# A change to a kernel

A Trainium2 kernel in raw Bass. Each change is traced through the code before it is run; then its result is given, and at the end why.

## The inputs

From the reference program:

~~~python
D_MODEL = 1024
BATCH = 1
SEQ = 512
DEPTH = 2
CHUNK = 64
N_MIXERS = 2
HEAD_SIZE = 64
N_HEADS = D_MODEL // HEAD_SIZE
D_FF = 4 * D_MODEL
CONV_WIDTH = 3
D_DECAY_LORA = 64
D_AAA_LORA = 64
D_MV_LORA = 32
D_GATE_LORA = 160
N_CONV_LAYERS = (DEPTH + 1) // 2
N_RWKV_LAYERS = DEPTH // 2
N_VRES = max(N_RWKV_LAYERS - 1, 0)
N_MOD = 6
NORM_EPS = 1e-6
GN_EPS = 64e-5
N_A_LAYERS = DEPTH // 2
N_B_LAYERS = DEPTH - N_A_LAYERS
GDN_HEADS = 8
GDN_DK = 128
GDN_DV = 128
GDN_KDIM = GDN_HEADS * GDN_DK
GDN_VDIM = GDN_HEADS * GDN_DV
QKV_DIM = 2 * GDN_KDIM + GDN_VDIM
GDN_PROJ_DIM = QKV_DIM + GDN_VDIM + 2 * GDN_HEADS
CONV_WIDTH_2 = 4
SB_HEADS = 8
SB_DH = D_MODEL // SB_HEADS
SB_DIM = SB_HEADS * SB_DH
Q_BLOCK = 128
D_FF_2 = -(-8 * D_MODEL // (3 * 256)) * 256
EPS = 1e-6
_drawn_inputs = setup_inputs
def setup_inputs(seed=0):
    out = dict(first_inputs(seed))
    for name, value in second_inputs(seed + 1).items():
        if name != "x":
            out[name + "_2"] = value
    return out
def setup_inputs(seed=0):
    import zlib
    import numpy as np
    out = dict(_drawn_inputs(seed))
    spreads = {}
    factors = {'rw_w1': 8.0,
     'rw_w2': 8.0,
     'rw_a0': 7.363,
     'rw_a1': 7.137,
     'rw_a2': 7.176,
     'rw_k_k': 2.97,
     'rw_ln_w': 7.011,
     'rw_ln_b': 8.0,
     'attn_norm_2': 5.245,
     'ffn_norm_2': 5.213,
     'gdn_o_gain_2': 8.0,
     'kv_norm_2': 24.507,
     'k_gain_2': 24.186,
     'sb_q_gain_2': 23.656}
    for name, (base, spread) in spreads.items():
        noise = np.random.default_rng([zlib.crc32(name.encode()), seed]).standard_normal(out[name].shape)
        drawn = base * np.exp(spread * noise) if base else spread * noise
        out[name] = __import__('jax').numpy.asarray(drawn.astype(out[name].dtype))
    for name, factor in factors.items():
        out[name] = (out[name] * factor).astype(out[name].dtype)
    return out
~~~

## The kernel

This version passes the check below. Parts that the changes do not touch are left out, as marked.

~~~python
from contextlib import ExitStack
import numpy as np
import concourse.bass as bass
from concourse import mybir
from concourse.alu_op_type import AluOpType as ALU
F32 = mybir.dt.float32
F32R = mybir.dt.float32r
ACT = mybir.ActivationFunctionType
SCRATCH = 4096
P = 128
T = 512
KT = 8
D = 1024
COLS = {}
def _cols():
    at = 0
# ... lines 17 to 91 left out
        self.handle, self.n, self.value, self.final = handle, 0, {}, False
    def up(self, *step):
        self.n += 1
        if not self.final and step in self.value:
            raise ValueError(f"{self.handle.name} {step} counted twice")
        if self.final and self.value.get(step) != self.n:
            raise ValueError(f"{self.handle.name} {step} counted otherwise")
        self.value[step] = self.n
        return self.handle, 1
    def at(self, *step):
        return self.handle, (self.value[step] if self.final else 1)
# ... lines 103 to 106 left out
    def use(self, key, tally, *step, hold=False):
        while self.n % len(self.tiles) in self.held:
            self.n += 1
        i = self.n % len(self.tiles)
        self.n += 1
        if hold:
            self.held.add(i)
        if key in self.turn:
            raise ValueError(f"{key} planned twice")
        self.turn[key] = (i, self.last[i], tally)
        self.last[i] = (tally, step)
    def let_go(self, key):
        self.held.discard(self.turn[key][0])
    def tile(self, key):
        return self.tiles[self.turn[key][0]]
    def free(self, key):
        _, last, tally = self.turn[key]
        return last[0].at(*last[1]) if last else (tally.handle, 0)
class Nothing:
    def then_inc(self, sem, n):
        return self
# ... lines 128 to 134 left out
    def wait_ge(self, sem, value):
        pass
# ... lines 137 to 139 left out
    def wait_ge(self, sem, value):
        if self.reached.get(sem.name, 0) < value:
            self.reached[sem.name] = value
            self.e.wait_ge(sem, value)
# ... lines 144 to 147 left out
class Scalar(Engine):
    def __init__(self, e):
        super().__init__(e)
        self.activation, self.table = e.activation, e.preload_act_table_set
# ... lines 152 to 162 left out
def build(nc, x, cols, crow, tab, w, lo2, out):
    ctx = ExitStack()
    with ctx:
        at = [SCRATCH + 128]
# ... lines 167 to 172 left out
        X = place("X", [P, KT, T], F32)
# ... lines 174 to 189 left out
        RST = place("RST", [P, T], F32)
        ACC = place("ACC", [P, T], F32)
        TMP = place("TMP", [P, 2, T], F32)
        SM = place("SM", [P, 64], F32)
        row_at = at[0]
        CROW = place("CROW", [P, D], F32)
        assert at[0] <= 229368, at[0]
        W0 = place("W0", [P, 16, D], F32, ar_at)
# ... lines 198 to 206 left out
        def eps_col(v):
            a, _ = TAB["eps"]
            return TB[:, a + EPS[v]:a + EPS[v] + 1]
        def tb(name, rows=slice(0, P)):
            a, n = TAB[name]
            return TB[rows, a:a + n]
# ... lines 213 to 215 left out
        PS = [ctx.enter_context(nc.psum_tensor(f"ps{i}", [P, 512], F32)) for i in range(8)]
# ... lines 217 to 227 left out
        mm, norm_mm = tally("dense_summed"), tally("norm_summed")
        scan_mm, gdn_mm, att_mm = tally("scan_summed"), tally("gdn_summed"), tally("att_summed")
        hi, half, out_act = tally("weight_high"), tally("input_high"), tally("out_activated")
        norm_act, square = tally("norm_activated"), tally("squared")
        scan_act, gdn_act, att_act = tally("scan_activated"), tally("gdn_activated"), tally("att_activated")
        lo, ada = tally("weight_low"), tally("modulation_summed")
        norm_vec, out_vec, res = tally("norm_vector"), tally("out_vector"), tally("residual_added")
# ... lines 235 to 239 left out
        chunk = [pos for pos, (name, _) in enumerate(sched) if name != "ada"]
        number = {sched[pos]: j for j, pos in enumerate(chunk)}
# ... lines 242 to 245 left out
        J = {"conv_in": runs("cin", 0, 12), "conv_out": runs("cout", 0, 4), "r": runs("rkv", 0, 4),
             "k": runs("rkv", 4, 4), "v": runs("rkv", 8, 4), "wo": runs("wo", 0, 4), "ab": runs("gab", 0, 1),
# ... lines 248 to 258 left out
        for tag, js in J.items():
            for n, j in enumerate(js):
# ... lines 261 to 278 left out
        big, sml, tmp = Ring(PS[0:4]), Ring(PS[4:8]), Ring([TMP[:, 0, :], TMP[:, 1, :]])
# ... lines 280 to 300 left out
        def vector_low(e, j, part=0, parts=1):
# ... lines 302 to 304 left out
            cut = slice(n * part // parts, n * (part + 1) // parts)
# ... lines 306 to 308 left out
            if part == parts - 1:
# ... lines 310 to 323 left out
        def vector_scale(e, pos):
# ... lines 325 to 327 left out
            for c, n, tag in ((P, 1, "W"), (P + 64, 4, "A")):
                a = COLS["mu"][0] + 8 * n
                part = tile[:, :, c:c + 64]
                e.tensor_tensor(part, part, CC[:, a:a + 8][:, :, None].broadcast_to((P, KT, 64)),
# ... lines 332 to 339 left out
        def modulation(e, f, tile, before):
# ... lines 341 to 343 left out
            e.tensor_tensor_reduce(out=ADA[:, 2 * d:2 * d + 2, :], in0=tile, in1=CROW[:, :].rearrange("p (a b) -> p a b", a=2),
                                   scale=1.0, scalar=col("ada_b", f), op0=ALU.mult, op1=ALU.add,
# ... lines 346 to 351 left out
        def vector_gain(e, tag, g0, layer, which, s):
            a = 48 * layer + 8 * which
            g = COLS["norm_g"][0] + g0
            e.wait_ge(s_cols, 16)
            e.wait_ge(*ada.at(a + 7))
            e.scalar_tensor_tensor(out=SM[:, s:s + 8], in0=MOD[:, a:a + 8], scalar=1.0, in1=CC[:, g:g + 8],
                                   op0=ALU.add, op1=ALU.mult).then_inc(*norm_vec.up(tag, "gain"))
        def plan_squares(tag):
            for k in range(1, KT):
                plan_square(tag, k)
        def plan_square(tag, k):
            if k == KT - 1 and tag != "final":
                tmp.use(("square", tag, k), norm_mm, tag)
            else:
                tmp.use(("square", tag, k), sumsq, tag, k)
        def squares_of(tag):
# ... lines 368 to 373 stand in the diff
                if t == "attn0":
                    scale = SM[:, 56 + k:57 + k]
                    e.wait_ge(*norm_vec.at("both", "root"))
                if k:
                    e.wait_ge(*tmp.free(("square", t, k)))
                e.activation(tmp.tile(("square", t, k)) if k else sums_of(t)[:, :], X[:, k, :], ACT.Square,
                             scale=scale).then_inc(*square.up(t, k))
        def pool_squares(e, tag):
            for k in range(1, KT):
                for t in squares_of(tag):
                    if k == KT - 1 and t != "final":
                        continue
                    e.wait_ge(*square.at(t, k))
                    if k > 1:
                        e.wait_ge(*sumsq.at(t, k - 1))
                    e.tensor_tensor(sums_of(t)[:, :], sums_of(t)[:, :], tmp.tile(("square", t, k)),
                                    ALU.add).then_inc(*sumsq.up(t, k))
        def scalar_both(e):
            g = CC[:, COLS["final_g"][0]:COLS["final_g"][0] + 8]
            e.wait_ge(*norm_vec.at("both", "v"))
            e.activation(SM[:, 48:56], SM[:, 56:64], ACT.Ln).then_inc(*norm_act.up("both", "ln"))
            e.wait_ge(*norm_act.at("both", "ln"))
            e.activation(SM[:, 48:56], SM[:, 48:56], ACT.Exp, scale=-0.5).then_inc(*norm_act.up("both", "exp"))
        def vector_both(e):
            a, b = COLS["final_g"][0], COLS["attn_norm"][0]
            g, v, r, t = CC[:, a:a + 8], SM[:, 56:64], SM[:, 48:56], SM[:, 16:24]
            e.wait_ge(s_cols, 16)
            e.tensor_tensor(v, g, g, ALU.mult).then_inc(*norm_vec.up("both", "g2"))
            e.wait_ge(*norm_vec.at("both", "g2"))
            e.tensor_scalar(v, v, 1e-6, None, ALU.add).then_inc(*norm_vec.up("both", "v"))
            yield
            e.wait_ge(*norm_act.at("both", "exp"))
            e.tensor_tensor(t, r, r, ALU.mult).then_inc(*norm_vec.up("both", "r2"))
            e.wait_ge(*norm_vec.at("both", "r2"))
            e.tensor_tensor(t, t, v, ALU.mult).then_inc(*norm_vec.up("both", "r"))
            e.wait_ge(*norm_vec.at("both", "r"))
            e.tensor_scalar(t, t, -0.5, 1.5, ALU.mult, ALU.add).then_inc(*norm_vec.up("both", "s"))
            e.wait_ge(*norm_vec.at("both", "s"))
            e.tensor_tensor(t, t, r, ALU.mult).then_inc(*norm_vec.up("both", "rstd"))
            e.wait_ge(*norm_vec.at("both", "rstd"))
            e.tensor_tensor(v, v, t, ALU.mult).then_inc(*norm_vec.up("both", "root"))
# ... lines 415 to 426 stand in the diff
                e.wait_ge(*square.at(tag, 7))
                o = e.matmul(sml.tile(("rms", tag))[:, :], tb("ones"), tmp.tile(("square", tag, 7)), start=False,
                             stop=True)
            o.then_inc(*norm_mm.up(tag))
        def scalar_rsqrt(e, into, ps, scale, eps, step, *key):
            n = into.shape[0]
            e.activation(into, ps, ACT.Ln, scale=scale, bias=eps_col(eps)[0:n]).then_inc(*step.up(*key, "ln"))
            e.wait_ge(*step.at(*key, "ln"))
            e.activation(into, into, ACT.Exp, scale=-0.5).then_inc(*step.up(*key, "exp"))
        def vector_rsqrt(e, into, also, ps, scale, eps, step, *key):
            e.scalar_tensor_tensor(out=also, in0=ps, scalar=eps / scale, in1=into, op0=ALU.add,
                                   op1=ALU.mult).then_inc(*step.up(*key, "r"))
            e.wait_ge(*step.at(*key, "r"))
            e.scalar_tensor_tensor(out=also, in0=also, scalar=-0.5 * scale, in1=into, op0=ALU.mult,
                                   op1=ALU.mult).then_inc(*step.up(*key, "s"))
            e.wait_ge(*step.at(*key, "s"))
# ... lines 443 to 452 stand in the diff
                                ALU.add).then_inc(*norm_vec.up(tag, "eps"))
            e.wait_ge(*tmp.free(("rms", tag)))
            vector_rsqrt(e, RST[:, :], tmp.tile(("rms", tag)), sml.tile(("rms", tag))[:, :], 1.0 / D, eps,
                         norm_vec, tag)
        def plan_split(tag):
            for k in range(KT):
                tmp.use(("split", tag, k), norm_vec, tag, "lo", k)
        def vector_split(e, tag, gcol, bcol, of=None, ks=range(KT)):
            def low(k):
                e.wait_ge(*half.at(tag, k))
                t = tmp.tile(("split", tag, k))
                if bcol:
                    e.scalar_tensor_tensor(out=HL[:, k, :], in0=t, scalar=bcol(k), in1=HH[:, k, :].bitcast(F32),
                                           op0=ALU.add, op1=ALU.subtract).then_inc(*norm_vec.up(tag, "lo", k))
                else:
                    e.tensor_tensor(HL[:, k, :], t, HH[:, k, :].bitcast(F32),
# ... lines 469 to 471 left out
            for k in ks:
                e.wait_ge(*tmp.free(("split", tag, k)))
                e.scalar_tensor_tensor(out=tmp.tile(("split", tag, k)), in0=X[:, k, :], scalar=gcol(k),
                                       in1=RST[:, :], op0=ALU.mult,
# ... lines 476 to 481 left out
        def scalar_split(e, tag, bcol, free, of=None, ks=range(KT)):
            if free and not of:
                e.wait_ge(*mm.at(*free))
            for k in ks:
# ... lines 486 to 488 left out
                e.activation(HH[:, k, :], tmp.tile(("split", tag, k)), ACT.Identity,
                             bias=bcol(k) if bcol else 0.0).then_inc(*half.up(tag, k))
        def split_high(tag):
            return lambda k: half.at(tag, k)
        def split_low(tag):
            return lambda k: norm_vec.at(tag, "lo", k)
        def tensor_group(e, tag, n, group, k, H, L, high, low, ring=None):
# ... lines 496 to 505 left out
            for m in group:
                ps, cs = ring.tile((tag, m)), slice(P * (m - first), P * (m - first) + P)
                e.matmul(ps[:, :], wh[:, k, cs], H[:, k, :], start=(k == 0), stop=False)
                e.matmul(ps[:, :], wl[:, k, cs], H[:, k, :], start=False, stop=False)
            if n == 0:
                e.wait_ge(*low(k))
            for m in group:
                ps, cs = ring.tile((tag, m)), slice(P * (m - first), P * (m - first) + P)
                o = e.matmul(ps[:, :], wh[:, k, cs], L[:, k, :], start=False, stop=(k == kt - 1))
# ... lines 515 to 518 left out
        def tensor_dense(e, tag, H, L, high, low, after=None, hooked=True, begun=(0,), norm=None, first=0):
            for n, j in enumerate(J[tag]):
                if n < first:
                    continue
# ... lines 523 to 525 left out
                for group in ([tiles] if n == 0 else [[m] for m in tiles]):
                    for k in range(begun[n] if n < len(begun) else 0, kt):
                        if norm and n == 0 and k == kt - 1:
                            tensor_rms(e, norm)
# ... lines 530 to 532 left out
                            after(m)
        def plan_residual(tag, squares):
            for n, j in enumerate(J[tag]):
                plan_take(j)
                per = shape(j)[2] // P
                for m in range(n * per, n * per + per):
                    big.use((tag, m), res, tag, m)
                    for t in squares_of(squares) if squares and m else ():
                        plan_square(t, m)
        def vector_residual(e, tag, gcol, layer, which, then=None):
            for m, ks in residual_turns(tag, then):
                if m % (8 // len(J[tag])) == 0:
                    vector_take(e, ("take", J[tag][m * len(J[tag]) // 8]))
                for k in ks[0]:
                    vector_low_input(e, then, k)
                ps = big.tile((tag, m))
# ... lines 549 to 556 stand in the diff
                    vector_low_input(e, then, k)
        def vector_low_input(e, tag, k):
            e.wait_ge(*half.at(tag, k))
            e.scalar_tensor_tensor(out=HL[:, k, :], in0=X[:, k, :], scalar=UNSCALED[tag](k),
                                   in1=HH[:, k, :].bitcast(F32), op0=ALU.mult,
                                   op1=ALU.subtract).then_inc(*norm_vec.up(tag, "lo", k))
        UNSCALED = {"ffn0": lambda k: col("ffn_norm", k), "ffn1": lambda k: col("ffn_norm", 8 + k),
                    "kv": lambda k: col("kv_norm", k), "attn1": lambda k: col("attn_norm", 8 + k)}
        def residual_turns(tag, then):
            for m in range(8):
                if not then:
                    yield m, ((), ())
                elif tag in ("gout", "so"):
                    yield m, (range(7), (7,)) if m == 7 else ((), ())
                else:
                    yield m, ((), (m,))
        def scalar_residual(e, tag, squares, then=None, before=None):
            for m, ks in residual_turns(tag, then):
                if m % (8 // len(J[tag])) == 0:
# ... lines 576 to 581 stand in the diff
                    scalar_square(e, squares, m)
                for k in ks[1]:
                    scalar_high_input(e, then, k, mm.at(*before) if before else mm.at(tag, 7))
        def scalar_high_input(e, tag, k, free):
            e.wait_ge(*free)
            e.activation(HH[:, k, :], X[:, k, :], ACT.Identity, scale=UNSCALED[tag](k)).then_inc(*half.up(tag, k))
        def plan_conv():
            plan_rms("conv")
            for k in range(3):
                sml.use(("shift", k), norm_act, "shift", k)
            plan_split("conv")
            for n, j in enumerate(J["conv_in"]):
                plan_take(j)
                for m in (2 * n, 2 * n + 1):
                    if m % 6 in (0, 2):
                        big.use(("conv_in", m), out_act, "conv_in", m)
# ... lines 598 to 602 left out
            plan_residual("conv_out", "mlp0")
        def conv_ring(m):
            return sml if m in (4, 5) else big
# ... lines 606 to 609 left out
        def tensor_shift(e, k):
            e.wait_ge(s_ad[k], 32)
            e.wait_ge(*sml.free(("shift", k)))
            for q in range(KT):
                o = e.matmul(sml.tile(("shift", k))[:, 0:1], W0[:, k, P * q:P * q + P], CSIL[:, q:q + 1],
                             start=(q == 0), stop=(q == KT - 1))
            o.then_inc(*norm_mm.up("shift", k))
        def tensor_conv(e):
            e.wait_ge(s_tab, 16)
            e.wait_ge(*sml.free(("rms", "conv")))
            e.wait_ge(*norm_vec.at("conv", "sum", KT - 1))
            e.matmul(sml.tile(("rms", "conv"))[:, :], tb("ones"), ACC[:, :], start=True,
                     stop=True).then_inc(*norm_mm.up("conv"))
            e.wait_ge(*norm_act.at("silu columns"))
# ... lines 624 to 633 left out
            tensor_dense(e, "conv_out", GH, GL, conv_high, conv_low)
        def first_shift(k):
            return norm_act.at("shift", k) if k < 3 else ada.at(k)
        def scalar_conv(e):
            for k in range(KT):
                e.wait_ge(s_x[k // 2], 16)
                e.activation(HX[:, k, :] if k else ACC[:, :], X[:, k, :], ACT.Square).then_inc(*square.up("conv", k))
            e.wait_ge(s_row, 16)
            e.activation(CROW[:, :], CROW[:, :], ACT.Silu).then_inc(*norm_act.up("silu"))
            e.wait_ge(s_cols, 16)
            c0 = COLS["c"][0]
            e.activation(CSIL, CC[:, c0:c0 + KT], ACT.Silu).then_inc(*norm_act.up("silu columns"))
            scalar_rms(e, "conv")
            scalar_high(e, 0)
            for k in range(KT):
                g = col("norm_g", k)
                e.wait_ge(*ada.at(KT + k))
                e.activation(SM[:, 8 + k:9 + k], MOD[:, 8 + k:9 + k], ACT.Identity, scale=g,
                             bias=g).then_inc(*norm_act.up("gain", k))
                if k < 3:
                    e.wait_ge(*norm_mm.at("shift", k))
                    e.activation(MOD[:, k:k + 1], sml.tile(("shift", k))[:, 0:1], ACT.Identity,
                                 bias=col("ada_b", k)).then_inc(*norm_act.up("shift", k))
                e.wait_ge(*first_shift(k))
                e.wait_ge(*norm_vec.at("conv", "t", k))
                e.activation(HH[:, k, :], tmp.tile(("split", "conv", k)), ACT.Identity,
                             bias=modcol(0, 0, k)).then_inc(*half.up("conv", k))
# ... lines 661 to 664 left out
            for n, j in enumerate(J["conv_in"]):
                scalar_take(e, ("take", j))
                for m in (2 * n, 2 * n + 1):
# ... lines 668 to 673 left out
                    elif m % 6 in (4, 5):
                        e.wait_ge(*out_vec.at("y", m))
                        e.wait_ge(*norm_mm.at("shift", 2))
                        e.wait_ge(*ada.at(KT - 1))
                        e.activation(GH[:, k, :], CV[:, m % 2, :], ACT.Identity).then_inc(*out_act.up("conv_hi", k))
            scalar_residual(e, "conv_out", "mlp0")
        def vector_first(e, f):
            e.wait_ge(*norm_act.at("silu"))
# ... lines 682 to 684 left out
        def vector_first_low(e, k):
            e.wait_ge(*half.at("conv", k))
# ... lines 687 to 690 left out
        def vector_conv(e):
            for k in range(1, KT):
                e.wait_ge(*square.at("conv", k))
# ... lines 694 to 700 left out
            for k in range(KT):
                e.wait_ge(*tmp.free(("split", "conv", k)))
                e.wait_ge(*norm_act.at("gain", k))
                e.scalar_tensor_tensor(out=tmp.tile(("split", "conv", k)), in0=X[:, k, :], scalar=SM[:, 8 + k:9 + k],
                                       in1=RST[:, :], op0=ALU.mult,
# ... lines 706 to 718 left out
            for n, j in enumerate(J["conv_in"]):
# ... lines 720 to 749 left out
            vector_residual(e, "conv_out", lambda m: modcol(0, 2, m), 0, 2)
        def pool_conv(e):
            e.wait_ge(*ada.at(2 * KT - 1))
            e.memset(U[:, :, 0:2], 0.0).then_inc(*scan_pool.up("pad"))
            pool_squares(e, "mlp0")
        def load_first(e, k):
            for f in (KT + k, k):
                e.dma_start(W0[:, f, :], w["ada"][f // 2, :, D * (f % 2):D * (f % 2) + D]).then_inc(s_ad[k], 16)
        def plan_up(tag):
            for n, j in enumerate(J[tag]):
# ... lines 760 to 767 left out
        def scalar_up(e, tag, before):
            for n, j in enumerate(J[tag]):
                scalar_take(e, ("take", j))
                for m in (2 * n, 2 * n + 1):
# ... lines 772 to 776 left out
                    e.activation(t, t, ACT.Square).then_inc(*out_act.up(tag, "square", m))
                    e.wait_ge(*out_act.at(tag, "square", m))
                    e.wait_ge(*mm.at(*before))
                    e.activation(GH[:, m, :], t, ACT.Identity).then_inc(*out_act.up(tag, "high", m))
        def vector_up(e, tag):
            for n, j in enumerate(J[tag]):
# ... lines 783 to 806 left out
        def vector_mlp(e, a):
            s = 16 + 16 * a
            vector_gain(e, f"mlp{a}", 16 * a + 8, a, 4, s)
            both = vector_both(e) if a else iter(())
            next(both, None)
            vector_rms(e, f"mlp{a}")
            vector_split(e, f"mlp{a}", lambda k: SM[:, s + k:s + k + 1], lambda k: modcol(a, 3, k))
            for g in range(2):
                vector_up(e, f"up{a}{g}")
                next(both, None)
# ... lines 817 to 838 left out
        def vector_gate(e, tag, norm):
            for n, j in enumerate(J[tag]):
                vector_take(e, ("take", j))
                if n == 0 and norm:
                    vector_rms(e, norm)
                    e.wait_ge(*norm_vec.at(norm, "rstd"))
# ... lines 845 to 850 left out
                e.tensor_tensor(t, t, RST[:, :], ALU.mult).then_inc(*out_vec.up(tag, "rescaled", n))
# ... lines 852 to 863 left out
        def tensor_swiglu(e, a):
            for g in range(2):
                tensor_dense(e, f"gu{a}{g}", HH, HL, split_high(f"ffn{a}"), split_low(f"ffn{a}"),
                             norm=None if g else f"ffn{a}")
# ... lines 868 to 916 left out
        def tensor_lora(e):
# ... lines 918 to 922 left out
            for k in range(KT):
                e.wait_ge(*half.at("h", k))
# ... lines 925 to 938 left out
            for k in range(KT):
                e.wait_ge(*half.at("mixG", k))
# ... lines 941 to 953 left out
            tensor_rms(e, "rwkv")
# ... lines 955 to 965 left out
        def scalar_projections(e):
            scalar_rms(e, "rwkv")
            scalar_take(e, ("take", J["lora"][0]))
            e.wait_ge(*mm.at("down01", 7))
            for k in range(KT):
                e.wait_ge(*norm_vec.at("ht", k))
                e.activation(HT[:, k, 1:T + 1], tmp.tile(("ht", k)), ACT.Identity,
                             bias=modcol(1, 0, k)).then_inc(*half.up("ht", k))
                e.wait_ge(*half.at("ht", k))
                e.wait_ge(*scan_pool.at("first"))
                e.activation(PH[:, k, :], HT[:, k, :], ACT.Identity).then_inc(*half.up("h", k))
# ... lines 977 to 996 left out
        def vector_mix(e, tag, n):
            def low(k):
                e.wait_ge(*half.at("mix" + tag, k))
# ... lines 1000 to 1012 left out
        def vector_projections(e):
            vector_gain(e, "rwkv", 16, 1, 1, 24)
            vector_rms(e, "rwkv")
            e.wait_ge(*norm_vec.at("rwkv", "rstd"))
            def low(k):
                e.wait_ge(*half.at("h", k))
                e.tensor_tensor(PL[:, k, :], HT[:, k, :], PH[:, k, :].bitcast(F32),
                                ALU.subtract).then_inc(*norm_vec.up("h", "lo", k))
            for k in range(KT):
                e.wait_ge(*tmp.free(("ht", k)))
                e.scalar_tensor_tensor(out=tmp.tile(("ht", k)), in0=X[:, k, :], scalar=SM[:, 24 + k:25 + k],
                                       in1=RST[:, :], op0=ALU.mult, op1=ALU.mult).then_inc(*norm_vec.up("ht", k))
# ... lines 1025 to 1039 left out
        def pool_projections(e):
            e.wait_ge(*mm.at("down01", 7))
            e.memset(HT[:, :, 0:1], 0.0).then_inc(*scan_pool.up("first"))
            e.wait_ge(*scan_pool.at("first"))
            for k in range(KT):
                e.wait_ge(*half.at("ht", k))
# ... lines 1046 to 1237 left out
                o = e.matmul(prep_b.tile(("at", m))[rows(hh), 64 * c:64 * c + 64], RI[b][rows(hh), c, 128:192],
                             tb("idk", rows(hh)), start=True, stop=True)
# ... lines 1240 to 1271 left out
        def scalar_pre(e, m):
# ... lines 1273 to 1283 left out
            e.wait_ge(*scan_vec.at("sums", m))
            e.activation(T0, T6, ACT.Square).then_inc(*scan_act.up("kk2", m))
# ... lines 1286 to 1293 left out
            e.activation(DI, h64(T1), ACT.Exp, scale=-NE).then_inc(*scan_act.up("ep", m))
            e.activation(T3, T1, ACT.Exp, scale=NE).then_inc(*scan_act.up("em", m))
# ... lines 1296 to 1304 left out
            e.activation(RH[b][:, :, 64:128], h64(prep_b.tile(("at", m))[:, :]),
                         ACT.Copy).then_inc(*scan_act.up("at", m))
# ... lines 1307 to 1321 left out
        def vector_pre(e, m):
# ... lines 1323 to 1334 left out
            e.tensor_tensor_scan(T1, RM[:, :], T0, 0.0, ALU.mult, ALU.add).then_inc(*scan_vec.up("sums", m))
# ... lines 1336 to 1369 left out
            e.tensor_reduce(MEAN, v3, mybir.AxisListType.X, ALU.add).then_inc(*scan_vec.up("mean", m))
# ... lines 1371 to 1384 left out
            e.tensor_tensor(TT[b][:, :, :], BG[b][:, :, 128:192], over(tb2("up"), 8),
                            ALU.mult).then_inc(*scan_vec.up("t00", m))
# ... lines 1387 to 1395 left out
        def pool_pre(e, m):
# ... lines 1397 to 1418 left out
            for g in range(2):
                e.wait_ge(*scan_vec.at("gb", m, g))
                e.tensor_tensor(BG[b][:, 4 * g:4 * g + 4, 64:192], BG[b][:, 4 * g:4 * g + 4, 64:192],
                                over(tb("rwm"), 4), ALU.mult).then_inc(*scan_pool.up("masked", m, g))
# ... lines 1423 to 1428 left out
            e.tensor_tensor(TT[b][:, :, :], TT[b][:, :, :], over(tb("idk"), 8), ALU.add).then_inc(*scan_pool.up("t0", m))
# ... lines 1430 to 1554 left out
        def scalar_post(e, m):
# ... lines 1556 to 1564 left out
            e.activation(F1, PY[:, :], ACT.Square).then_inc(*scan_act.up("y2", m))
# ... lines 1566 to 1575 left out
        def vector_post(e, m):
# ... lines 1577 to 1601 left out
            e.tensor_reduce(SSQ, h64(F1), mybir.AxisListType.X, ALU.add).then_inc(*scan_vec.up("ssq", m))
            yield
            yield
            e.wait_ge(*scan_act.at("tail", m, "exp"))
# ... lines 1606 to 1624 left out
        def tensor_wo(e, n):
            if n < 2:
                return
            e.wait_ge(*lo.at(J["wo"][0]))
            for k in range(3):
                tensor_group(e, "wo", 0, [0, 1], k, HH, HL, scan_high, scan_low)
            yield
            for k in range(3, 7):
                tensor_group(e, "wo", 0, [0, 1], k, HH, HL, scan_high, scan_low)
# ... lines 1634 to 1657 left out
            tensor_dense(e, "wo", HH, HL, scan_high, scan_low, begun=(7,))
# ... lines 1659 to 1672 left out
        def pool_rwkv(e):
            pool_projections(e)
            e.wait_ge(*norm_vec.at("mixv", "t", 7))
            e.memset(RM[:, :], 1.0).then_inc(*scan_pool.up("ones"))
            e.wait_ge(*scan_pool.at("ones"))
# ... lines 1678 to 1841 left out
        def tensor_project(e, h):
            for n, j in enumerate(J[f"gin{h}"]):
                wh, wl = halves(j)
                for r in (2 * n, 2 * n + 1):
# ... lines 1846 to 1848 left out
                    for k in range(KT):
                        e.wait_ge(*norm_vec.at("attn0", "lo", k))
# ... lines 1851 to 1893 left out
        def tensor_sums(e, h, r):
            sq = SETS[h % 2][("e", "w")[r]]
            e.wait_ge(*gdn_b.free(("sums", h)))
            e.wait_ge(*gdn_act.at("square", h, r))
            for c2 in range(4):
                o = e.matmul(gdn_b.tile(("sums", h))[:, 4 * r + c2:4 * r + c2 + 1], sq[:, P * c2:P * c2 + P],
                             tb("ones")[:, 0:1], start=True, stop=True)
            if r:
                o.then_inc(*gdn_mm.up("sums", h))
        def tensor_head(e, h):
# ... lines 1904 to 1921 left out
            for c2, p in PAIRS:
                cs = slice(P * c2 + 64 * p, P * c2 + 64 * p + 64)
# ... lines 1924 to 1929 left out
            for c2 in range(4):
                cs = slice(P * c2, P * c2 + P)
# ... lines 1932 to 1942 left out
            for lev in range(1, GDN_LEVELS):
# ... lines 1944 to 1950 left out
                if lev == 1:
                    e.wait_ge(*gdn_act.at("silu", h, 2))
                    e.wait_ge(*gdn_b.free(("vt", h)))
                    for c2 in range(4):
                        cs = slice(P * c2, P * c2 + P)
# ... lines 1956 to 2023 left out
            for c2 in range(4):
                cs = slice(P * c2, P * c2 + P)
# ... lines 2026 to 2032 left out
        def scalar_head(e, h):
# ... lines 2034 to 2037 left out
            for r in range(3):
# ... lines 2039 to 2043 left out
                if r < 2:
# ... lines 2045 to 2047 left out
                    e.activation((SQ, SK)[r][:, :], dst[r], ACT.Square).then_inc(*gdn_act.up("square", h, r))
# ... lines 2049 to 2054 left out
            e.activation(tiny(h, 3), tiny(h, 1), ACT.Ln).then_inc(*gdn_act.up("norm", h, "ln"))
            e.wait_ge(*gdn_act.at("norm", h, "ln"))
            e.activation(tiny(h, 3), tiny(h, 3), ACT.Exp, scale=-0.5).then_inc(*gdn_act.up("norm", h, "exp"))
# ... lines 2058 to 2080 left out
            e.activation(WT[:, :], OT[:, :], ACT.Square).then_inc(*gdn_act.up("osq", h))
# ... lines 2082 to 2085 left out
            e.activation(tiny(h, 7), tiny(h, 7), ACT.Exp, scale=-0.5).then_inc(*gdn_act.up("o", h, "exp"))
# ... lines 2087 to 2097 left out
        def vector_head(e, h):
# ... lines 2099 to 2127 left out
            ps = gdn_b.tile(("sums", h))
            e.wait_ge(*gdn_mm.at("sums", h))
            e.tensor_scalar(sk, ps[:, 4:8], 1e-6, None, ALU.add).then_inc(*gdn_vec.up("sk", h))
            e.tensor_scalar(qs, ps[:, 0:4], DT2 / P, DT2 / P * 1e-6, ALU.mult,
                            ALU.add).then_inc(*gdn_vec.up("sums", h))
# ... lines 2133 to 2141 left out
            e.wait_ge(*gdn_act.at("norm", h, "exp"))
            newton(e, nk, nk2, sk, "norm", h)
            e.wait_ge(*gdn_vec.at("norm", h, "rstd"))
# ... lines 2145 to 2152 left out
            e.tensor_tensor(TTh[:, :, :], AL[:, :, 64:128], bc(tg2("up")), ALU.mult).then_inc(*gdn_vec.up("t00", h))
# ... lines 2154 to 2203 left out
            e.tensor_reduce(f, v4(WT[:, :]), mybir.AxisListType.X, ALU.add).then_inc(*gdn_vec.up("osum", h))
# ... lines 2205 to 2207 left out
            e.wait_ge(*gdn_act.at("o", h, "exp"))
# ... lines 2209 to 2218 left out
        def pool_head(e, h):
# ... lines 2220 to 2224 left out
            e.wait_ge(*gdn_mm.at("sums", h))
# ... lines 2226 to 2232 left out
            e.tensor_tensor(TTh[:, :, :], TTh[:, :, :], bc(tb("idk")), ALU.add).then_inc(*gdn_pool.up("t0", h))
# ... lines 2234 to 2247 left out
        def tensor_gdn(e):
            project = tensor_project(e, 0)
            tensor_rms(e, "attn0", EX)
            tensor_dense(e, "ab", HH, HL, split_high("attn0"), split_low("attn0"))
            tensor_rms(e, "final")
# ... lines 2253 to 2256 left out
            e.wait_ge(*sml.free(("gc",)))
            e.wait_ge(*sml.free(("betas",)))
# ... lines 2259 to 2273 left out
        def scalar_out(e, k):
            e.wait_ge(*mm.at("gin7", 3))
            e.wait_ge(*gdn_vec.at("of", k))
            e.activation(HH[:, k, :], OF[:, k, :], ACT.Identity).then_inc(*half.up("o", k))
            yield
        def scalar_gdn(e):
# ... lines 2280 to 2289 left out
            e.activation(t[0:8, :], t[0:8, :], ACT.Exp, scale=-1.0).then_inc(*gdn_act.up("exp"))
            e.wait_ge(*gdn_act.at("exp"))
            e.activation(t[0:8, :], t[0:8, :], ACT.Ln, bias=1.0).then_inc(*gdn_act.up("ln"))
            e.activation(GC[0:8, 192:193], col("a_log")[0:8], ACT.Exp).then_inc(*gdn_act.up("a"))
            e.wait_ge(*norm_vec.at("attn0", "t", 7))
# ... lines 2295 to 2306 left out
        def vector_out(e, k):
            e.wait_ge(*half.at("o", k))
# ... lines 2309 to 2311 left out
        def vector_gdn(e):
# ... lines 2313 to 2326 left out
            for c in range(8):
                cs = slice(64 * c, 64 * c + 64)
                o = e.tensor_tensor_scan(GG[0:8, cs], tb("ones")[0:8, 0:64], t[0:8, cs], 0.0, ALU.mult, ALU.add)
            o.then_inc(*gdn_vec.up("decay cum"))
            vector_rms(e, "final")
            e.wait_ge(*norm_vec.at("final", "rstd"))
            for k in range(KT):
                e.scalar_tensor_tensor(out=X[:, k, :], in0=X[:, k, :], scalar=col("final_g", k), in1=RST[:, :],
                                       op0=ALU.mult, op1=ALU.mult).then_inc(*norm_vec.up("final", "x", k))
# ... lines 2336 to 2338 left out
            e.tensor_copy(GC[:, 32:64], sml.tile(("betas",))[:, 0:32]).then_inc(*gdn_vec.up("betas"))
            e.tensor_copy(GC[:, 0:32], sml.tile(("gc",))[:, 0:32])
            e.tensor_copy(GC[:, 64:128], sml.tile(("gc",))[:, 64:128]).then_inc(*gdn_vec.up("columns"))
# ... lines 2342 to 2353 left out
        def pool_gdn(e):
            e.wait_ge(*mm.at("down11", 7))
# ... lines 2356 to 2375 left out
        RCOL = MOD[:, 0:4]
# ... lines 2377 to 2407 left out
        def tensor_norm(e, tag, m):
            e.wait_ge(*att_act.at(tag, "square", m))
            e.wait_ge(*sml.free((tag, m)))
            e.matmul(sml.tile((tag, m))[:, :], tb("ones"), SQ[:, m % 2, :], start=True,
                     stop=True).then_inc(*att_mm.up(tag, m))
        def scalar_norm(e, tag, m):
# ... lines 2414 to 2418 left out
            e.activation(into, into, ACT.Exp, scale=-0.5).then_inc(*att_act.up(tag, m, "exp"))
# ... lines 2420 to 2424 left out
        def vector_norm(e, tag, m):
            into, rstd, s = NORMED[tag][0], SQ[:, m % 2, :], tmp.tile((tag, m))
            e.wait_ge(*att_act.at(tag, m, "exp"))
# ... lines 2428 to 2440 left out
        def scalar_normed(e, tag):
            for n, j in enumerate(J[tag]):
                scalar_take(e, ("take", j))
                for m in (2 * n, 2 * n + 1):
# ... lines 2445 to 2453 left out
                    e.activation(SQ[:, m % 2, :], big.tile((tag, m))[:, :],
                                 ACT.Square).then_inc(*att_act.up(tag, "square", m))
        def vector_normed(e, tag):
            into, gain = NORMED[tag]
            for n, j in enumerate(J[tag]):
                vector_take(e, ("take", j))
                for m in (2 * n, 2 * n + 1):
                    if m == 1 and tag == "kk":
                        vector_rms(e, "sb")
                        e.wait_ge(*norm_vec.at("sb", "eps"))
# ... lines 2464 to 2466 left out
                    e.wait_ge(*att_act.at(tag, "square", m))
                    e.tensor_scalar(into[:, m, :], big.tile((tag, m))[:, :], col(gain), None,
                                    ALU.mult).then_inc(*att_vec.up(tag, "gain", m))
        def tensor_attend(e):
            for t in range(-1, len(ATTEND) + 3):
# ... lines 2472 to 2477 left out
                for h, j in unit(t - 3):
                    e.wait_ge(*att_act.at("exp", h, j))
# ... lines 2480 to 2496 left out
        def scalar_attend(e):
            for t in range(len(ATTEND) + 5):
                for h, j in unit(t):
# ... lines 2500 to 2506 left out
                    e.activation(L, L, ACT.Exp, scale=-1.0).then_inc(*att_act.up("abs exp", h, j))
                    e.wait_ge(*att_act.at("abs exp", h, j))
                    e.activation(L, L, ACT.Ln, bias=1.0).then_inc(*att_act.up("ln", h, j))
                for h, j in unit(t - 2):
# ... lines 2511 to 2516 left out
                    e.activation(ATT[h % 4][:, 0:w_], score_b.tile(("z", h, j))[:, 0:w_],
                                 ACT.Exp).then_inc(*att_act.up("exp", h, j))
# ... lines 2519 to 2522 left out
        def vector_attend(e):
            for t in range(len(ATTEND) + 5):
                for h, j in unit(t - 1):
# ... lines 2526 to 2531 left out
                    e.tensor_tensor(L[:, 0:P], L[:, 0:P], tb("cap"), ALU.min).then_inc(*att_vec.up("fail", h, j))
# ... lines 2533 to 2546 left out
        def tensor_sb(e):
            tensor_dense(e, "kk", HH, HL, split_high("kv"), split_low("kv"),
                         lambda m: tensor_norm(e, "kk", m - 1) if m else None, norm="sb")
            for n, j in enumerate(J["vv"]):
                wh, wl = halves(j)
                e.wait_ge(*lo.at(j))
                for i in range(4 * n, 4 * n + 4):
                    ps, ts = big.tile(("vv", i)), slice(P * (i % 4), P * (i % 4) + P)
                    e.wait_ge(*big.free(("vv", i)))
                    if i == 0:
                        e.wait_ge(*norm_vec.at("sb", "rstd"))
                        e.wait_ge(*sml.free(("rcol",)))
# ... lines 2559 to 2576 left out
        def scalar_sb(e):
            scalar_normed(e, "kk")
            for n, j in enumerate(J["vv"]):
                scalar_take(e, ("take", j))
                for i in range(4 * n, 4 * n + 4):
# ... lines 2582 to 2588 left out
                    e.activation(VT[:, i % 4, 256 * n:256 * n + 256], big.tile(("vv", i))[:, 0:256], ACT.Identity,
                                 scale=RCOL[:, i % 4:i % 4 + 1]).then_inc(*out_act.up("vv", i))
# ... lines 2591 to 2597 left out
        def vector_sb(e):
            vector_normed(e, "kk")
            for n, j in enumerate(J["vv"]):
                vector_take(e, ("take", j))
                if n == 0:
                    e.wait_ge(*att_mm.at("rcol"))
                    e.tensor_copy(RCOL, sml.tile(("rcol",))[:, 0:4]).then_inc(*att_vec.up("rcol"))
# ... lines 2605 to 2644 left out
        def scalar_program(e):
            e.dma_start(X[:, 0:2, :], x[:, 0:2, :]).then_inc(s_x[0], 16)
            e.dma_start(X[:, 4:6, :], x[:, 4:6, :]).then_inc(s_x[2], 16)
# ... lines 2648 to 2673 left out
        def sync_program(e):
            e.dma_start(X[:, 2:4, :], x[:, 2:4, :]).then_inc(s_x[1], 16)
            e.dma_start(X[:, 6:8, :], x[:, 6:8, :]).then_inc(s_x[3], 16)
# ... lines 2677 to 2683 left out
            for pos in range(3, len(sched)):
# ... lines 2685 to 2695 left out
                if sched[pos] == ("gin", 4):
                    e.wait_ge(*mm.at("down11", 7))
# ... lines 2698 to 2701 left out
            for m in range(KT):
                e.wait_ge(*res.at("dn11", m))
                e.dma_start(out[:, m, :], X[:, m, :]).then_inc(s_out, 16)
# ... lines 2705 to 2799 left out
~~~

## The check

Each version is built for the chip and then run in the instruction-level simulator with its race detector on. The run must end, and the outputs must be finite and agree with the reference within bounds. A version can fail by a data race, a semaphore race, a deadlock, NaN or inf, wrong values, a read of memory that it has not written, or a refusal by the build. The simulator fills memory that was never written with NaN and refuses most reads of bytes that still belong to an earlier tile.

## Change 1, to the kernel above

~~~diff
--- before.py
+++ after.py
@@ -368,6 +368,25 @@
             return ("attn0", "final") if tag == "final" else (tag,)
         def sums_of(tag):
             return EX if tag == "attn0" else ACC
+        HALVED = {"conv_out": "mlp0", "down01": "rwkv", "wo": "mlp1", "down11": "attn0"}
+        BEFORE = {norm: tag for tag, norm in HALVED.items()}
+        HALF = (slice(0, T // 2), slice(T // 2, T))
+        def scalar_last_square(e, tag, squares):
+            t = HALVED[tag]
+            e.table("natural_log_exp_and_others")
+            scale = 1.0
+            if t == "attn0":
+                scale = SM[:, 63:64]
+                e.wait_ge(*norm_vec.at("both", "root"))
+            e.wait_ge(*tmp.free(("square", t, 7)))
+            for h, (part, cs) in enumerate((((7, "half"), HALF[0]), ((7,), HALF[1]))):
+                e.wait_ge(*res.at(tag, *part))
+                e.activation(tmp.tile(("square", t, 7))[:, cs], X[:, 7, cs], ACT.Square,
+                             scale=scale).then_inc(*square.up(t, *part))
+            if squares == "final":
+                e.wait_ge(*tmp.free(("square", squares, 7)))
+                e.activation(tmp.tile(("square", squares, 7)), X[:, 7, :],
+                             ACT.Square).then_inc(*square.up(squares, 7))
         def scalar_square(e, tag, k):
             for t in squares_of(tag):
                 scale = 1.0
@@ -415,12 +434,22 @@
             e.tensor_tensor(r, g, CC[:, b:b + 8], ALU.mult).then_inc(*norm_vec.up("both", "gain"))
             yield
         def plan_rms(tag):
+            if tag in BEFORE:
+                sml.use(("rms", tag, "half"), norm_vec, tag, "half", "r")
             sml.use(("rms", tag), norm_vec, tag, "r")
             tmp.use(("rms", tag), norm_vec, tag, "rstd")
         def tensor_rms(e, tag, sums=ACC):
             e.wait_ge(s_tab, 16)
             last = tag == "final"
             e.wait_ge(*sumsq.at(tag, 7 if last else 6))
+            if tag in BEFORE:
+                for key, part, cs in (((tag, "half"), (7, "half"), HALF[0]), ((tag,), (7,), HALF[1])):
+                    e.wait_ge(*sml.free(("rms", *key)))
+                    e.matmul(sml.tile(("rms", *key))[:, cs], tb("ones"), sums[:, cs], start=True, stop=False)
+                    e.wait_ge(*square.at(tag, *part))
+                    e.matmul(sml.tile(("rms", *key))[:, cs], tb("ones"), tmp.tile(("square", tag, 7))[:, cs],
+                             start=False, stop=True).then_inc(*norm_mm.up(*key))
+                return
             e.wait_ge(*sml.free(("rms", tag)))
             o = e.matmul(sml.tile(("rms", tag))[:, :], tb("ones"), sums[:, :], start=True, stop=last)
             if not last:
@@ -443,10 +472,22 @@
             e.scalar_tensor_tensor(out=into, in0=also, scalar=1.5, in1=into, op0=ALU.add,
                                    op1=ALU.mult).then_inc(*step.up(*key, "rstd"))
         def scalar_rms(e, tag, eps=1e-6):
+            if tag in BEFORE:
+                for cs, key in ((HALF[0], (tag, "half")), (HALF[1], (tag,))):
+                    e.wait_ge(*norm_mm.at(*key))
+                    scalar_rsqrt(e, RST[:, cs], sml.tile(("rms", *key))[:, cs], 1.0 / D, eps, norm_act, *key)
+                return
             e.table("natural_log_exp_and_others")
             e.wait_ge(*norm_mm.at(tag))
             scalar_rsqrt(e, RST[:, :], sml.tile(("rms", tag))[:, :], 1.0 / D, eps, norm_act, tag)
         def vector_rms(e, tag, eps=1e-6):
+            if tag in BEFORE:
+                e.wait_ge(*tmp.free(("rms", tag)))
+                for cs, key in ((HALF[0], (tag, "half")), (HALF[1], (tag,))):
+                    e.wait_ge(*norm_act.at(*key, "exp"))
+                    vector_rsqrt(e, RST[:, cs], tmp.tile(("rms", tag))[:, cs], sml.tile(("rms", *key))[:, cs],
+                                 1.0 / D, eps, norm_vec, *key)
+                return
             e.wait_ge(*norm_act.at(tag, "exp"))
             if tag == "sb":
                 e.tensor_scalar(EX[:, :], sml.tile(("rms", tag))[:, :], 1e-6 / D, 1e-12, ALU.mult,
@@ -549,8 +590,10 @@
                 e.wait_ge(*mm.at(tag, m))
                 if gcol:
                     e.wait_ge(*ada.at(48 * layer + 8 * which + m))
-                    e.scalar_tensor_tensor(out=X[:, m, :], in0=ps[:, :], scalar=gcol(m), in1=X[:, m, :],
-                                           op0=ALU.mult, op1=ALU.add).then_inc(*res.up(tag, m))
+                    halved = tag in HALVED and m == 7
+                    for part, cs in (((7, "half"), HALF[0]), ((7,), HALF[1])) if halved else (((m,), slice(0, T)),):
+                        e.scalar_tensor_tensor(out=X[:, m, cs], in0=ps[:, cs], scalar=gcol(m), in1=X[:, m, cs],
+                                               op0=ALU.mult, op1=ALU.add).then_inc(*res.up(tag, *part))
                 else:
                     e.tensor_tensor(X[:, m, :], X[:, m, :], ps[:, :], ALU.add).then_inc(*res.up(tag, m))
                 for k in ks[1]:
@@ -576,6 +619,9 @@
                     scalar_take(e, ("take", J[tag][m * len(J[tag]) // 8]))
                 for k in ks[0]:
                     scalar_high_input(e, then, k, read(tag, (tag, 7), k))
+                if m == 7 and tag in HALVED:
+                    scalar_last_square(e, tag, squares)
+                    continue
                 if squares or then:
                     e.wait_ge(*res.at(tag, m))
                 if squares:
~~~

### Trace

1. The hunks, in order.
 - Hunk 1 adds `HALVED`, `BEFORE`, `HALF` and `scalar_last_square`. It touches the `square("…",7)` tmp tile, X[:,7], and the `square` steps (t,7,"half") and (t,7).
 - Hunk 2: `plan_rms` takes an extra `sml` slot for four norms, and `tensor_rms` makes two column halves in two banks.
 - Hunk 3: `scalar_rms` and `vector_rms` work by halves of RST, of the tmp "rms" tile and of the two banks. The table call is bypassed for these norms.
 - Hunk 4: `vector_residual` splits m = 7 into two writes, counted as `res` (tag,7,"half") and (tag,7).
 - Hunk 5: `scalar_residual` calls `scalar_last_square` at m = 7 and continues.

2. Residual write, m = 7, tag "conv_out". At m = 0 and m = 3, `halved` is False and the single tuple `((m,), slice(0, T))` gives `res.up(tag, m)` as before. At m = 7 the first trip writes X[:,7,0:256] from ps[:,0:256] and counts (conv_out,7,"half"); the second writes 256:512 and counts (conv_out,7). `mm.at(tag, m)` precedes both, so the bank is complete. Does the bank return too early? `big.use((tag, m), res, tag, m)` releases it on (tag,7), which is the second write. That closes it. The loop sits under `if gcol:`; a halved tag with gcol None would leave the step "half" uncounted. The printed conv_out call passes `modcol(0, 2, m)`; the calls for down01, wo and down11 are left out.

3. Scalar side. `e.wait_ge(*res.at(tag, *part))` asks for (7,"half") and then (7,). The first ACTIVATE reads X[:,7,0:256] while VectorE may still be writing X[:,7,256:512]: disjoint bytes. It writes the tmp tile columns 0:256. Was the tile free? `tmp.free(("square", t, 7))` is waited once before both halves. With two tmp tiles, mlp0's square 7 reuses square 5's tile, released by `sumsq(t,5)`. For attn0, `plan_residual` alternates attn0 and final, so attn0's square 7 reuses attn0's square 6, released by `sumsq(attn0,6)`. Neither needs anything later on ScalarE.

4. Scale and the final norm. The old scale for attn0 was `SM[:, 56 + k:57 + k]`; at k = 7 that is 63:64, the same column. The wait on ("both","root") is kept. For "down11" the "final" square of X[:,7,:] follows both res waits, and its own tmp.free is waited. `pool_squares` then finds `square.at("final",7)`. For attn0 it skips k = 7, so no pool read of half a tile exists.

5. Does `continue` drop something needed? It skips the `res.at` wait, the square, and the `ks[1]` high inputs. `ks` is non-empty only with `then`, and the UNSCALED keys are ffn0, ffn1, kv and attn1. conv_out is called without `then`; the other three precede mlp or scan norms that are not in UNSCALED, and their calls are not printed.

6. Tally names. The square order on ScalarE is (mlp0,7,"half"), then (mlp0,7). norm_mm: `up(*key)` gives (mlp0,"half") then (mlp0), which matches the step in `tmp.use(("square", tag, k), norm_mm, tag)`. norm_act gets (mlp0,"half","ln"/"exp") then (mlp0,"ln"/"exp"); norm_vec gets (mlp0,"half","r"/"s"/"rstd") and then the plain ones. No name repeats, so "counted twice" does not fire. Each of these added increments comes from one engine in program order, and a value n is reached only after all n increments, so the plain "rstd" covers both halves for readers such as `norm_vec.at("rwkv", "rstd")`.

7. PSUM on TensorE. For mlp0, bank A is `sml.tile(("rms","mlp0","half"))` columns 0:256, and bank B is the next sml slot, columns 256:512. Each gets start=True from `sums`, then start=False, stop=True from the square tile. Does B's start clear A's accumulation? The Trainium skill's PSUM page limits the clear to the bank holding the output; A and B are different slots among PS[4:8], and A's group is already closed. Does ScalarE read A during a write to A? `norm_mm.at(tag,"half")` is attached to A's last matmul, so a collision needs one bank and none is shared.

8. Evacuation. ACT Ln reads A and writes RST[:,0:256]; Exp runs in place after its ln wait. VectorE waits `norm_act.at(tag,"half","exp")`, then reads A while ACT may read B. The three rsqrt steps wait for one another inside a half. Bank A is released by `sml.use(..., norm_vec, tag, "half", "r")`, the last read of A; B is released by (tag,"r").

9. RST overwritten early? The first Ln used to follow norm_mm of the whole row, hence res 7; now it follows norm_mm half, hence res (7,"half"). For mlp0 the earlier RST readers are the conv split's VectorE instructions, issued before the residual, on a strict FIFO queue as the skill states for VectorE. Their results also feed, through HH and HL and then conv matmuls, the `mm.at(tag,7)` that precedes the half write. That order survives.

10. `tmp.free(("rms", tag))` now comes first in `vector_rms`. For mlp0 it is the tile of square 6, released by sumsq 6. If rms attn0 lands on attn0's square 7 tile, VectorE waits for norm_mm(attn0), the second half's matmul. Does that close a cycle? That matmul needs sumsq 6, square 7 and `sml.free` of B, whose earlier user is four slots back; none waits on the attn0 rsqrt. It costs overlap only.

11. The additional sml slot shifts later keys (rwkv, mlp1, final, gc, betas). Each goes through `sml.free(key)`, computed from `last`, so the shift is followed within the ring. Other rings such as gdn_b and prep_b may lie on the same banks, and their waits stand in lines left out.

12. Table: `natural_log_exp_and_others` is now requested before the last squares instead of in `scalar_rms`. Code between the two on ScalarE for mlp0, mlp1 and attn0 is left out; `scalar_projections` calls `scalar_rms` first. The skill says a shared set holds exp and ln together and that cheap functions are fillers in every set.

13. Legality: operands are [128,256] fp32, one PSUM input per VectorE instruction, N = 256 per matmul, column offsets 1024 bytes. `sums` keeps EX for attn0, and `sumsq.at(tag, 6)` is still waited before the branch. No SBUF is added.

14. Weighing: no printed line leads to a failure. The riskiest new access is ScalarE reading the first-half bank while TensorE accumulates the second half; the separate `sml.use(("rms", tag, "half"), ...)` slot together with the increment on the half's own last matmul closes it. What remains open is the shifted ring against unseen rings and unseen callers. The forecast is a pass.

Verdict before the run: it passes the check (chance of passing: 82 in 100).

### Result

The version passed the check. It also gave the right result on a Trainium2 chip.

## Why change 1 passed

A near version failed with a data race:

~~~text
PsumBankConflict: PSUM bank conflict (core 0): Activation READ(ps6) and the earlier PE WRITE(ps6) both use PSUM bank 6, partitions 0-31, and nothing orders them: the earlier instruction is PE instruction #797 and engine Activation is only synchronized with PE instructions through #795.
Prior Instruction I-9059 :  PE Matmult wait:S[squared]>=17 out=[dt.float32@ps6_set+256:[[512, 128], [1, 256]]] in=[dt.float32@TMP_64_set+768:[[1024, 128], [1, 256]], dt.float32@TB_58_set:[[963, 128], [1, 128]]] start_tensor_calc=False stop_tensor_calc=True tile_size=(128, 128) tile_position=(0, 0)  update:S[norm_summed]++1
[cut]
~~~

From that version to this one:

~~~diff
--- before.py
+++ after.py
@@ -435,4 +435,6 @@
             yield
         def plan_rms(tag):
+            if tag in BEFORE:
+                sml.use(("rms", tag, "half"), norm_vec, tag, "half", "r")
             sml.use(("rms", tag), norm_vec, tag, "r")
             tmp.use(("rms", tag), norm_vec, tag, "rstd")
@@ -441,12 +443,13 @@
             last = tag == "final"
             e.wait_ge(*sumsq.at(tag, 7 if last else 6))
-            e.wait_ge(*sml.free(("rms", tag)))
             if tag in BEFORE:
                 for key, part, cs in (((tag, "half"), (7, "half"), HALF[0]), ((tag,), (7,), HALF[1])):
-                    e.matmul(sml.tile(("rms", tag))[:, cs], tb("ones"), sums[:, cs], start=True, stop=False)
+                    e.wait_ge(*sml.free(("rms", *key)))
+                    e.matmul(sml.tile(("rms", *key))[:, cs], tb("ones"), sums[:, cs], start=True, stop=False)
                     e.wait_ge(*square.at(tag, *part))
-                    e.matmul(sml.tile(("rms", tag))[:, cs], tb("ones"), tmp.tile(("square", tag, 7))[:, cs],
+                    e.matmul(sml.tile(("rms", *key))[:, cs], tb("ones"), tmp.tile(("square", tag, 7))[:, cs],
                              start=False, stop=True).then_inc(*norm_mm.up(*key))
                 return
+            e.wait_ge(*sml.free(("rms", tag)))
             o = e.matmul(sml.tile(("rms", tag))[:, :], tb("ones"), sums[:, :], start=True, stop=last)
             if not last:
@@ -473,5 +476,5 @@
                 for cs, key in ((HALF[0], (tag, "half")), (HALF[1], (tag,))):
                     e.wait_ge(*norm_mm.at(*key))
-                    scalar_rsqrt(e, RST[:, cs], sml.tile(("rms", tag))[:, cs], 1.0 / D, eps, norm_act, *key)
+                    scalar_rsqrt(e, RST[:, cs], sml.tile(("rms", *key))[:, cs], 1.0 / D, eps, norm_act, *key)
                 return
             e.table("natural_log_exp_and_others")
@@ -483,5 +486,5 @@
                 for cs, key in ((HALF[0], (tag, "half")), (HALF[1], (tag,))):
                     e.wait_ge(*norm_act.at(*key, "exp"))
-                    vector_rsqrt(e, RST[:, cs], tmp.tile(("rms", tag))[:, cs], sml.tile(("rms", tag))[:, cs],
+                    vector_rsqrt(e, RST[:, cs], tmp.tile(("rms", tag))[:, cs], sml.tile(("rms", *key))[:, cs],
                                  1.0 / D, eps, norm_vec, *key)
                 return
~~~

The place most easily broken is the PSUM of the halved norm. `scalar_rms` lets ScalarE read the first half as soon as `norm_mm.at(tag, "half")` is reached, while TensorE goes on to write the second half. Different columns do not help if both halves share a bank: the Trainium skill's PSUM page says that two engines on one bank and quadrant collide even at disjoint columns, and must be ordered by bank.

The line that keeps it right is `sml.use(("rms", tag, "half"), norm_vec, tag, "half", "r")` in `plan_rms`. It takes a second slot of `Ring(PS[4:8])`, the very next one, so `sml.tile(("rms", *key))` names a different bank for each half.

The near version used `sml.tile(("rms", tag))` for both. Its message shows this: the PE write is to `ps6_set+256`, 256 columns, at `S[squared]>=17`, the second half's closing matmul, and Activation reads ps6 synchronized only through #795 while the write is #797. The reader is likely the first half's Ln; the message does not print that instruction. The lines that differ also move `sml.free` inside the loop, so each bank waits for its own previous user, and A is released by the first half's "r", its last read.

The trace in hindsight. Step 7 decided it, with step 8: separate slots, and the increment on each half's last matmul. One slip, in step 5: "the other three precede mlp or scan norms" does not fit down11, whose norm attn0 is used in `tensor_gdn`; attn0 is not a key of `UNSCALED` either, so the conclusion stands. Steps 2, 5, 9, 10 and 12 rested partly on left-out callers or neighbours; step 11's sharing with other rings did too. The pass settles those doubts for the simulator, and the separate chip run gave the right result.

To carry over. When a PSUM result is split by columns so that one engine reads the first part while TensorE writes the next, check that the parts lie in different banks and that each bank has its own release.
